# A change to a kernel

A Trainium2 kernel in raw Bass for eight cores. Each change is traced through the code before it is run; then its result is given, and at the end why.

## The inputs

From the reference program:

~~~python
D_MODEL = 1024
BATCH = 1
SEQ = 1024
DEPTH = 1
CHUNK = 64
PLE_DIM = 256
RET_HEADS = 4
RET_QK_DIM = 64
RET_V_DIM = 128
RET_ROT_BASE = 10000.0
ATT_Q_HEADS = 8
ATT_KV_HEADS = 2
ATT_HEAD_DIM = 64
WINDOW = 128
WINDOW_CHUNKS = WINDOW // CHUNK
ROPE_THETA = 500000.0
ROPE_DIM = ATT_HEAD_DIM // 4
D_FF = 2816
CONV_WIDTH = 3
LN_EPS = 1e-5
RMS_EPS = 1e-6
NEG_INF = -1e30
ALPHA = (2.0 * DEPTH) ** 0.25
BETA = (8.0 * DEPTH) ** -0.25
RET_Q_W = RET_HEADS * RET_QK_DIM
RET_V_W = RET_HEADS * RET_V_DIM
ATT_Q_W = ATT_Q_HEADS * ATT_HEAD_DIM
ATT_KV_W = ATT_KV_HEADS * ATT_HEAD_DIM
IN_WIDTHS = (RET_Q_W, RET_Q_W, RET_V_W, RET_V_W, ATT_Q_W, ATT_KV_W, ATT_KV_W)
IN_SCALES = (1.0, 1.0, BETA, 1.0, 1.0, 1.0, BETA)
IN_SPLITS = tuple(int(s) for s in np.cumsum(IN_WIDTHS)[:-1])
IN_COLS = sum(IN_WIDTHS)
MIX_WIDTH = RET_V_W + ATT_Q_W
kernel_name = "hybrid_retention_swa_sink_layer"
_drawn_inputs = setup_inputs
def setup_inputs(seed: int = 0) -> dict:
    key = jax.random.key(seed)
    ks = jax.random.split(key, 16)
    def nrm(k, shape, scale):
        return jax.random.normal(k, shape, jnp.float32) * scale
    x = nrm(ks[0], (BATCH, SEQ, D_MODEL), 1.0)
    p = nrm(ks[1], (DEPTH, BATCH, SEQ, PLE_DIM), 1.0)
    positions = (jax.random.randint(ks[2], (BATCH, 1), 0, 4096, jnp.int32)
                 + jnp.arange(SEQ, dtype=jnp.int32)[None, :])
    col_scale = jnp.concatenate([jnp.full((w,), s, jnp.float32) for w, s in zip(IN_WIDTHS, IN_SCALES)])
    w_in = nrm(ks[3], (DEPTH, D_MODEL, IN_COLS), D_MODEL ** -0.5) * col_scale
    w_out = nrm(ks[4], (DEPTH, MIX_WIDTH, D_MODEL), MIX_WIDTH ** -0.5 * BETA)
    attn_sinks = nrm(ks[5], (DEPTH, ATT_Q_HEADS), 0.5)
    ln1_g = 1.0 + nrm(ks[6], (DEPTH, D_MODEL), 0.02)
    ln1_b = nrm(ks[7], (DEPTH, D_MODEL), 0.02)
    w_up = nrm(ks[8], (DEPTH, D_MODEL, 2 * D_FF), D_MODEL ** -0.5)
    conv_w = nrm(ks[9], (DEPTH, CONV_WIDTH, 2 * D_FF), CONV_WIDTH ** -0.5)
    conv_b = nrm(ks[10], (DEPTH, 2 * D_FF), 0.02)
    w_down = nrm(ks[11], (DEPTH, D_FF, D_MODEL), D_FF ** -0.5 * BETA)
    ln2_g = 1.0 + nrm(ks[12], (DEPTH, D_MODEL), 0.02)
    ln2_b = nrm(ks[13], (DEPTH, D_MODEL), 0.02)
    w_ple_gate = nrm(ks[14], (DEPTH, D_MODEL, D_MODEL), D_MODEL ** -0.5)
    w_ple_proj = nrm(ks[15], (DEPTH, PLE_DIM, D_MODEL), PLE_DIM ** -0.5)
    return {"x": x, "p": p, "positions": positions, "w_in": w_in, "w_out": w_out,
            "attn_sinks": attn_sinks, "ln1_g": ln1_g, "ln1_b": ln1_b, "w_up": w_up,
            "conv_w": conv_w, "conv_b": conv_b, "w_down": w_down, "ln2_g": ln2_g,
            "ln2_b": ln2_b, "w_ple_gate": w_ple_gate, "w_ple_proj": w_ple_proj}
def setup_inputs(seed=0):
    import zlib
    import numpy as np
    out = dict(_drawn_inputs(seed))
    spreads = {}
    factors = {'attn_sinks': 8.0,
     'ln1_g': 2.9,
     'ln1_b': 3.079,
     'conv_b': 7.234,
     'ln2_g': 3.214,
     'ln2_b': 3.055}
    for name, (base, spread) in spreads.items():
        noise = np.random.default_rng([zlib.crc32(name.encode()), seed]).standard_normal(out[name].shape)
        drawn = base * np.exp(spread * noise) if base else spread * noise
        out[name] = __import__('jax').numpy.asarray(drawn.astype(out[name].dtype))
    for name, factor in factors.items():
        out[name] = (out[name] * factor).astype(out[name].dtype)
    return out
~~~

## The kernel

This version passes the check below. Parts that the changes do not touch are left out, as marked.

~~~python
import itertools
import numpy as np
import concourse.bass as bass
from concourse import mybir
from contextlib import ExitStack
P = 128
CORES = 8
TOKENS = 1024
MODEL = 1024
NK = MODEL // P
CHUNK = 64
RET_HEADS, RET_QK, RET_V = 4, 64, 128
PAIRS = RET_HEADS // 2
Q_HEADS, KV_HEADS, HEAD = 8, 2, 64
GROUP = Q_HEADS // KV_HEADS
FF = 2816
NF = FF // P
ROPE_DIM = HEAD // 4
HALF_R, HALF_A = RET_QK // 2, ROPE_DIM // 2
ALPHA = 2.0 ** 0.25
LN_EPS, RMS_EPS = 1e-5, 1e-6
HALO = 2
QW = P + HALO
WIN = 2 * P
Q0 = WIN - QW
PRE_T = TOKENS // P - 2
W = 512
MASKED = -1e30
WARM_UP = 8
ANGLE_MAGIC = 1.5 * 2.0 ** 23
TWO_PI = (6.28125, 1.9340515136718750e-3, 1.2551362e-6)
PI_BELOW = 3.1415925
EXCHANGE = [(d + HALF_A) % ROPE_DIM if d < ROPE_DIM else d for d in range(32)]
A_FREQ_R, A_FREQ_A, A_FREQ_PRE = 0, 1, 2
A_END = A_FREQ_PRE + HALF_R
B_QDEC = 0
B_KDEC = B_QDEC + PAIRS * QW
B_KDEC_PRE = B_KDEC + RET_HEADS
B_SDEC = B_KDEC_PRE + PRE_T * RET_HEADS
B_IDENT = B_SDEC + PAIRS
B_DECAY = B_IDENT + P
B_DECAY_H = B_DECAY + RET_HEADS * P
B_END = B_DECAY_H + RET_HEADS * HALO
C_PREV_MASK, C_HALO_KEEP = 0, 1
S_SINK, S_SINK_H, S_LN1 = 2, 6, 8
S_END = S_LN1 + 2 * NK
UNIT = 2048
SLOTS = 14
PREVIOUS = ["xT0", "xT1", "xT2", "x0", "x1", "x2"]
OTHERS = ["xw", "rk_hi", "x0_hi", "x1_hi", "x2_hi", "kx"]
GATES = 4
UNITS = ["rk", "xw", "rk_hi", "akv", "rq", "aq0", "aq1", "rg0", "rg1", "rv0", "rv1", "xT0", "xT1", "xT2", "x0", "x0_hi",
         "x1", "x1_hi", "x2", "x2_hi", "kx", "out3", "out0", "out1", "out2"]
LEAD = ["rk", "akv"]
LEAD_CUTS = (0, 1, 2, 4, 6, NK)
SLOT = {"akv": 0, "rq": 1, "aq0": 2, "aq1": 3, "rg0": 4, "rg1": 5, "xT0": 6, "xT1": 7, "rk": 8, "rv0": 9, "rv1": 10,
        "rk_hi": 11, "xw": 12, "xT2": 13, "x0": 0, "x1": 1, "x2": 2, "x0_hi": 3, "x1_hi": 4, "x2_hi": 5, "kx": 6, "out3": 7,
        "out0": 8, "out1": 11, "out2": 13}
TURNS = [0, 3, 1, 4, 2, 5, 6, 9, 10, 8]
GATE_HI = [12, 7, 13, 11]
# ... lines 61 to 63 left out
GATE_PARTS = 4
GATE_FROM = 4
# ... lines 66 to 69 left out
    SLOT[_u] = _ring.pop(0)
# ... lines 71 to 73 left out
SHARED = [u for u in UNITS if u not in PREVIOUS + OTHERS + LEAD] + ["ple"]
def build(nc, lead, xw, x_units, w_units, cst_a_in, cst_q_in, cst_b_in, small_in, pos_in, conv_in, ln2, pT_in, out):
    fp32, f32r = mybir.dt.float32, mybir.dt.float32r
    ALU, ACT, AX = mybir.AluOpType, mybir.ActivationFunctionType, mybir.AxisListType
    ctx = ExitStack()
    with ctx:
        offsets = {}
        place = {"next": nc.sbuf_base + (-nc.sbuf_base) % 64}
        def sb(name, shape, dt=fp32):
            t = nc.alloc_sbuf_tensor_at(name, [P] + list(shape), dt, offset=place["next"])
            offsets[t.name] = place["next"]
            size = 4 * int(np.prod(shape))
            place["next"] += size + (-size) % 32
            assert place["next"] <= nc.sbuf_top, name
            return t
        def over(name, first, shape, dt=fp32):
            return nc.alloc_sbuf_tensor_at(name, [P] + list(shape), dt, offset=offsets[first.name])
        def sem(name):
            return ctx.enter_context(nc.semaphore(name))
        slots = [sb(f"slot{j}", [UNIT]) for j in range(SLOTS)]
        parts = [over(f"part{j}", slots[j], [UNIT], f32r) for j in range(SLOTS)]
        rk_hi, rk_lo = parts[SLOT["rk_hi"]][:, :], parts[SLOT["rk"]][:, :]
        xT = slots[SLOT["xw"]][:, :].rearrange("p (k t) -> p k t", k=NK)
        cst_a, cst_b = sb("cst_a", [A_END]), sb("cst_b", [B_END])
        small = sb("small", [S_END])
# ... lines 99 to 101 left out
        minus_half, eps_rms, eps_ln = sb("minus_half", [1]), sb("eps_rms", [1]), sb("eps_ln", [1])
        res, res_sq = sb("res", [NK, QW]), sb("res_sq", [NK, QW])
        mixT, hT = sb("mixT", [NK, QW]), sb("hT", [NK, QW])
        rstd1, bias_h, halo = sb("rstd1", [QW]), sb("bias_h", [NK]), sb("halo", [NK, HALO])
        newton = sb("newton", [QW])
        pT = sb("pT", [2, P])
        ple_w = over("ple_w", res, [UNIT])
        assert offsets[res.name] + 4 * UNIT <= offsets[mixT.name]
        x_hi = [over("x_hi0", res, [UNIT], f32r), over("x_hi1", mixT, [UNIT], f32r)]
        first_half = place["next"]
        xT2_hi = sb("xT2_hi", [UNIT], f32r)
        tall_hi = {"xT0": x_hi[0][:, :], "xT1": x_hi[1][:, :], "xT2": xT2_hi[:, :]}
        flat_hi = {f"x{j}": parts[SLOT[f"x{j}_hi"]][:, :] for j in range(3)}
        N_TRIG = 2 * WIN + PRE_T * HALF_R
        posi, pos = sb("posi", [WIN + PRE_T], mybir.dt.int32), sb("pos", [WIN + PRE_T])
# ... lines 117 to 127 left out
        k_pre = sb("k_pre", [PRE_T, RET_HEADS * RET_QK])
        k_hi = over("k_hi", rk_raw, [PRE_T, RET_HEADS * RET_QK], f32r)
        assert offsets[rk_raw.name] + 4 * PRE_T * RET_HEADS * RET_QK <= offsets[rkT.name]
        k_lo = over("k_lo", k_pre, [PRE_T, RET_HEADS * RET_QK], f32r)
        w_sums, w_sum, x_sum = over("w_sums", rq_rot, [4, NK]), over("w_sum", sin, [NK]), over("x_sum", by_sin, [QW])
        kx = slots[SLOT["kx"]][:, :].rearrange("p (k c) -> p k c", k=NK)
        hg = over("hg", k_pre, [NK, QW + 1])
        state_o = sb("state_o", [PAIRS, RET_V])
        k_prev = sb("k_prev", [RET_HEADS * RET_QK])
        score, score_h = sb("score", [RET_HEADS, P]), sb("score_h", [RET_HEADS, HALO])
        probs, probs_h = sb("probs", [2, 4, P]), sb("probs_h", [KV_HEADS, P])
        u0, u_shift = over("u0", probs, [2, QW]), over("u_shift", probs_h, [2])
        probsT, probsT_h = sb("probsT", [2, 4, P]), sb("probsT_h", [KV_HEADS, GROUP * HALO])
        stat = sb("stat", [3, 6, 4])
        y_sq, y_normed, y_rstd = sb("y_sq", [2, 2 * QW]), sb("y_normed", [2, 2 * QW]), sb("y_rstd", [2, 2 * QW])
        k_tables = over("k_tables", y_sq, [2, PRE_T, RET_HEADS, HALF_R])
        assert offsets[y_sq.name] + 4 * 2 * PRE_T * RET_HEADS * HALF_R <= place["next"]
        cos_k, sin_k = k_tables[:, 0, :, :, :], k_tables[:, 1, :, :, :]
        swapped = over("swapped", probs, [2 * WIN + PAIRS * QW])
        rk_sw, rq_sw = swapped[:, 0:2 * WIN], swapped[:, 2 * WIN:2 * WIN + PAIRS * QW]
        place["end"], place["next"] = place["next"], first_half
        conv_ab, g_ff = sb("conv_ab", [2, 2, P]), sb("g_ff", [2, P])
        g_hi, g_lo = sb("g_hi", [4, P], f32r), sb("g_lo", [4, P], f32r)
        down_hi, down_lo = sb("down_hi", [3, MODEL], f32r), sb("down_lo", [3, MODEL], f32r)
        gains = sb("gains", [2, MODEL])
        bn, mean = sb("bn", [2, 6]), sb("mean", [2])
        var2, rstd2 = sb("var2", [1]), sb("rstd2", [1])
        centred, h2 = sb("centred", [MODEL]), sb("h2", [MODEL])
        h2T_hi, h2T_lo = sb("h2T_hi", [NK, P], f32r), sb("h2T_lo", [NK, P], f32r)
        sig, o = sb("sig", [MODEL]), sb("o", [MODEL])
        assert max(place["next"], place["end"]) <= nc.sbuf_top
        gate_hi = [parts[j][:, :] for j in GATE_HI]
        ident = cst_b[:, B_IDENT:B_DECAY]
        decayT = cst_b[:, B_DECAY:B_DECAY_H].rearrange("p (h i) -> p h i", h=RET_HEADS)
        decayT_h = cst_b[:, B_DECAY_H:B_END].rearrange("p (h i) -> p h i", h=RET_HEADS)
        q_decay = cst_b[:, B_QDEC:B_KDEC].rearrange("p (n i) -> p n i", n=PAIRS)
        k_decay = cst_b[:, B_KDEC:B_KDEC_PRE]
        k_decay_pre = cst_b[:, B_KDEC_PRE:B_SDEC].rearrange("p (t h) -> p t h", t=PRE_T)
        state_decay = cst_b[:, B_SDEC:B_IDENT]
        prev_mask, halo_keep = small[:, C_PREV_MASK:C_PREV_MASK + 1], small[:, C_HALO_KEEP:C_HALO_KEEP + 1]
        sink, sink_h = small[:, S_SINK:S_SINK_H], small[0:GROUP * HALO, S_SINK_H:S_LN1]
        ln1_g, ln1_b = small[:, S_LN1:S_LN1 + NK], small[:, S_LN1 + NK:S_END]
        trig_r = (cos[:, 0:WIN], sin[:, 0:WIN])
        trig_a = (cos[:, WIN:2 * WIN], sin[:, WIN:2 * WIN])
        trig_pre = tuple(t[:, 2 * WIN:N_TRIG].rearrange("p (t f) -> p t f", t=PRE_T) for t in (cos, sin))
        banks = [ctx.enter_context(nc.psum_tensor(f"bank{j}", [P, W], fp32)) for j in range(8)]
        def bank(j):
            return banks[j][:, :]
        U_BANK, D_BANK, T_BANK, GATE_BANK = ((6, 7), (0, 2)), (3, 1), (6, 7, 1, 2), (0, 3, 6)
        OUT_BANK, GROUPS = (0, 7, 6), (slice(0, 3), slice(3, 6), slice(6, NK))
        Z_TILES = (slice(0, 2), slice(2, 5), slice(5, NK))
        Z_LAST = Z_TILES[-1]
        PIECES = (slice(0, W), slice(W, 2 * W - P), slice(2 * W - P, 2 * W))
        def before(u):
            return next((v for v in reversed(UNITS[:UNITS.index(u)]) if SLOT[v] == SLOT[u]), None)
        landed = {u: sum(SLOT[v] == SLOT[u] and v not in OTHERS + LEAD for v in UNITS[:n + 1])
                  for n, u in enumerate(UNITS)}
        def unit(u, shape, buffer=slots):
            t = buffer[SLOT[u]][:, :]
            return t.rearrange("p (a b) -> p a b", a=shape[0]) if len(shape) == 2 else \
                t.rearrange("p (a b c) -> p a b c", a=shape[0], b=shape[1])
        unit_in = [sem(f"unit_in{j}") for j in range(SLOTS)]
        lead_in = {u: [sem(f"{u}_in{j}") for j in range(len(LEAD_CUTS) - 1)] for u in ("rk", "xw", "akv")}
        cst_a_s, cst_q_s, cst_b_s, pos_s, small_s, conv_s, pT_s, gains_s = (
            sem(n) for n in ("cst_a", "cst_q", "cst_b", "pos", "small", "conv", "pT", "gains"))
        out_s = sem("out")
        filled, alpha_s = sem("filled"), sem("alpha")
        angle_s, sine_s = sem("angle"), sem("sine")
        proj_rk, proj_ak, proj_rq, proj_aq, proj_v, proj_rg = (
            sem("proj_" + n) for n in ("rk", "ak", "rq", "aq", "v", "rg"))
        raw_rk, raw_ak, raw_rq, raw_aq = (sem("raw_" + n) for n in ("rk", "ak", "rq", "aq"))
        swap_rk, swap_rq = sem("swap_rk"), sem("swap_rq")
        rot_rk, rot_ak, rot_rq, rot_aq = (sem("rot_" + n) for n in ("rk", "ak", "rq", "aq"))
        v_s, v_even_s, silu_s = sem("v"), sem("v_even"), sem("silu")
        rk_hi_s, rk_lo_s, xT_lo_s, x_lo_s, x_hi_s = (
            sem(n) for n in ("rk_hi", "rk_lo", "xT_lo", "x_lo", "x_hi"))
        pre_proj, pre_read, pre_rot, k_hi_s, k_lo_s = (sem(n) for n in ("pre_proj", "pre_read", "pre_rot", "k_hi", "k_lo"))
        kprev_T, kprev_s = sem("kprev_T"), sem("kprev")
        r_score, r_decayed = sem("r_score"), sem("r_decayed")
        a_score, a_max, a_rest, a_exp, a_prob, a_pT, a_pT_s, a_y, a_mix = (
            sem("a_" + n) for n in ("score", "max", "rest", "exp", "prob", "pT", "pT_s", "y", "mix"))
        kx_done, kx_s, own_done, own_s, st_done, st_s = (
            sem(n) for n in ("kx_done", "kx", "own_done", "own", "st_done", "st"))
        r_y, r_sq, r_ms, r_rstd, r_mix = (sem("r_" + n) for n in ("y", "sq", "ms", "rstd", "mix"))
        o_done, r_added = sem("o_done"), sem("r_added")
        l_weights, l_mean, l_x, l_sq, l_var, l_rstd, l_z, l_h, l_halo = (
            sem("l_" + n) for n in ("weights", "mean", "x", "sq", "var", "rstd", "z", "h", "halo"))
        u_done, c_init, c_a, c_done, gelu_s, g_mul, g_hi_s, g_lo_s, down_hi_s, down_lo_s, d_done, d_half = (
            sem(n) for n in ("u_done", "c_init", "c_a", "c_done", "gelu", "g_mul", "g_hi", "g_lo", "down_hi", "down_lo",
                             "d_done", "d_half"))
        ple_s, l_hg, l_h_last, u0_s = (sem(n) for n in ("ple", "l_hg", "l_h_last", "u0"))
        ple_done, centred_d, centred_a = sem("ple_done"), sem("centred_d"), sem("centred_a")
        n_var, n_rstd, n_cg, n_h, n_T, n_hi, n_lo = (
            sem("n_" + n) for n in ("var", "rstd", "cg", "h", "T", "hi", "lo"))
        gate_hi_s, gate_lo_s = sem("gate_hi"), sem("gate_lo")
        gt_done, sig_s, gt_add = (sem(n) for n in ("gt_done", "sig", "gt_add"))
        dve_s, act_s = sem("dve"), sem("act")
        FILLS = 7
        GATE_TASKS = GATES * GATE_PARTS
        QUARTER = MODEL // 4
        def gate_part(q):
            return q // GATE_PARTS, slice(q % GATE_PARTS * (UNIT // GATE_PARTS),
                                          (q % GATE_PARTS + 1) * (UNIT // GATE_PARTS))
        def wait_unit(engine, u):
            engine.wait_ge(unit_in[SLOT[u]], 16 * landed[u])
        def lead_tile(u, j):
            a, b = LEAD_CUTS[j:j + 2]
            return slots[SLOT[u]][:, a * WIN:b * WIN]
        def lead_part(u, j):
            a, b = LEAD_CUTS[j:j + 2]
            flat, at = (xw, 0) if u == "xw" else (lead, LEAD.index(u) * P * UNIT)
            return flat[at + a * P * WIN:at + b * P * WIN].rearrange("(p c) -> p c", p=P)
        def flat_block(k, t):
            j, at = divmod((k * PRE_T + t) * P, UNIT)
            return j, slice(at, at + P)
        FLAT_READ = [max(k for k in range(NK) for t in range(PRE_T) if flat_block(k, t)[0] == j) + 1 for j in range(3)]
        def last_use(u):
            kind = u.rstrip("0123456789")
            j = int(u[len(kind):] or 0)
            return {"rk": (pre_proj, PRE_T), "rk_hi": (pre_proj, PRE_T), "xw": (l_x, 1),
                    "akv": (proj_v, 1), "rq": (proj_rq, 1), "aq": (proj_aq, j + 1), "rg": (proj_rg, j + 1),
                    "rv": (st_done, 1), "kx": (st_done, 1),
                    "xT": (pre_proj, 2 * j + 2),
                    "x": (kx_done, FLAT_READ[j % 3]), "x0_hi": (kx_done, FLAT_READ[0]), "x1_hi": (kx_done, FLAT_READ[1]),
                    "x2_hi": (kx_done, FLAT_READ[2]),
                    "out": (o_done, (1, 2, 2, 3)[j % 4]),
                    "up": (u_done, 2 * j + 2), "down": (down_lo_s, 2 * j + 2)}[kind]
        block = ctx.enter_context(nc.Block())
        @block.sync
        def _(sp):
            def load(u):
                if before(u):
                    sp.wait_ge(*last_use(before(u)))
                src = x_units[PREVIOUS.index(u)] if u in PREVIOUS else w_units[SHARED.index(u)]
                sp.dma_start(slots[SLOT[u]][:, :], src).then_inc(unit_in[SLOT[u]], 16)
            for j in range(len(LEAD_CUTS) - 1):
                sp.dma_start(lead_tile("rk", j), lead_part("rk", j)).then_inc(lead_in["rk"][j], 16)
                if j % 2:
                    sp.dma_start(lead_tile("akv", j), lead_part("akv", j)).then_inc(lead_in["akv"][j], 16)
                if j == 2:
                    sp.dma_start(posi[:, :], pos_in).then_inc(pos_s, 16)
                    sp.dma_start(cst_a[:, :], cst_a_in).then_inc(cst_a_s, 16)
            load("rq")
            sp.dma_start(cst_b[:, 0:B_IDENT], cst_q_in).then_inc(cst_q_s, 16)
            for u in ("aq0", "aq1", "rg0", "rg1"):
                load(u)
            sp.dma_start(small[:, :], small_in).then_inc(small_s, 16)
            sp.dma_start(cst_b[:, B_IDENT:B_END], cst_b_in).then_inc(cst_b_s, 16)
            for u in UNITS[UNITS.index("rv0"):UNITS.index("kx")]:
                if u not in OTHERS:
                    load(u)
            sp.dma_start(pT[:, :, :], pT_in).then_inc(pT_s, 16)
            sp.dma_start(conv[:, :, :], conv_in).then_inc(conv_s, 16)
            for u in UNITS[UNITS.index("out3"):]:
                if u == f"up{NF // 2}":
                    sp.wait_ge(o_done, 3)
                    sp.dma_start(gains[:, :, :], ln2).then_inc(gains_s, 16)
                load(u)
            sp.wait_ge(l_var, 1)
            sp.wait_ge(l_h, Z_LAST.start)
            sp.wait_ge(l_h_last, 1)
            sp.dma_start(ple_w[:, :], w_units[SHARED.index("ple")]).then_inc(ple_s, 16)
            for n, cols in enumerate(PIECES):
                sp.wait_ge(gt_add, n + 1)
                sp.dma_start(out[:, cols], o[:, cols]).then_inc(out_s, 16)
            sp.wait_ge(out_s, 16 * len(PIECES))
        @block.tensor
        def _(pe):
            mm = nc.tensor.matmul
            def three(dst, a_hi, a_lo, b_hi, b_lo, first, last):
                mm(dst, a_hi, b_hi, start=first, stop=False)
                mm(dst, a_hi, b_lo, start=False, stop=False)
                return mm(dst, a_lo, b_hi, start=False, stop=last)
            def columns(dst, w, x):
                for k in range(NK):
                    last = mm(dst, w(k), x(k), start=k == 0, stop=k == NK - 1)
                return last
            def tokens(dst, x, w):
                for k in range(NK):
                    last = mm(dst, x(k), w(k), start=k == 0, stop=k == NK - 1)
                return last
            def window(k):
                return xT[:, k, :]
            def queries(k):
                return xT[:, k, Q0:WIN]
# ... lines 313 to 316 left out
            RK_BANK = (0, 7)
            def lead_piece(u, k):
                if k in LEAD_CUTS:
                    pe.wait_ge(lead_in[u][LEAD_CUTS.index(k)], 16)
# ... lines 321 to 336 left out
            def project(u, dst, done):
                wait_unit(pe, u)
                w = unit(u, (NK, 256))
                for n in range(2):
                    last = columns(dst[:, n * QW:(n + 1) * QW], lambda k: w[:, k, n * P:(n + 1) * P], queries)
                last.then_inc(done, 1)
# ... lines 343 to 377 left out
            def transpose(dst, src, rows=P):
                return nc.tensor.transpose(dst, src, ident[0:rows, 0:rows])
# ... lines 380 to 390 left out
            PRE_BANK = (7, 0)
# ... lines 392 to 460 left out
            def retention_out(h):
                return bank(1 + h // 2)[:, (h % 2) * QW:(h % 2 + 1) * QW]
            def values_of(block, h):
                return rv[:, block, h * RET_V:(h + 1) * RET_V]
# ... lines 465 to 480 left out
            OUT_TILES = [range(g.start, g.stop) for g in GROUPS]
            def out_part(n, heads, first, last):
                for k in heads:
                    for m in OUT_TILES[n]:
                        w = unit(f"out{m // 2}", (NK, 256))
                        i = m - OUT_TILES[n][0]
                        ins = mm(bank(OUT_BANK[n])[:, i * QW:(i + 1) * QW], w[:, k, (m % 2) * P:(m % 2 + 1) * P],
                                 mixT[:, k, :], start=first and k == heads[0] and i == 0,
                                 stop=last and k == heads[-1] and m == OUT_TILES[n][-1], skip_group_check=True)
                return ins
# ... lines 491 to 545 left out
                def high(half):
                    cols = slice(half * W, (half + 1) * W)
                    mm(bank(D_BANK[half]), g_hi[:, f % 4, :], down_hi[:, f % 3, cols], start=False, stop=False,
                       skip_group_check=True)
                    mm(bank(D_BANK[half]), g_hi[:, f % 4, :], down_lo[:, f % 3, cols], start=False, stop=False,
                       skip_group_check=True)
                def low(half):
                    cols = slice(half * W, (half + 1) * W)
                    if half == 0:
                        pe.wait_ge(g_lo_s, f + 1)
                    return mm(bank(D_BANK[half]), g_lo[:, f % 4, :], down_hi[:, f % 3, cols], start=False,
                              stop=f == NF - 1, skip_group_check=True)
# ... lines 558 to 565 left out
            def residual():
                pe.wait_ge(alpha_s, 1)
                for k in range(NK):
                    mm(bank(D_BANK[k // 4])[:, (k % 4) * P:(k % 4 + 1) * P], hT[:, k, HALO:QW], alpha_ident[:, :],
                       start=k % 4 == 0, stop=False, skip_group_check=True)
# ... lines 571 to 578 left out
            def embed(parts):
                for q, k in parts:
                    dst = bank(4 + q // 2)[:, q % 2 * QUARTER:(q % 2 + 1) * QUARTER]
                    last = mm(dst, pT[:, k, :], ple_rows[:, k, q * QUARTER:(q + 1) * QUARTER], start=k == 0, stop=k == 1)
                return last
            EMBED = [(q, k) for q in range(4) for k in range(2)]
# ... lines 585 to 592 left out
            def turn(q):
                pe.wait_ge(n_h, q + 1)
                for i in range(2):
                    last = transpose(bank(T_BANK[q])[:, i * P:(i + 1) * P],
                                     h2[:, q * QUARTER + i * P:q * QUARTER + (i + 1) * P])
                last.then_inc(n_T, 1)
            def gate_columns(k, piece):
                return slice((k % 2) * MODEL + piece.start, (k % 2) * MODEL + piece.stop)
            def gate_high_rows(n, k):
                dst = bank(GATE_BANK[n])[:, 0:PIECES[n].stop - PIECES[n].start]
                cols = gate_columns(k, PIECES[n])
                if n == 0 and k % 2 == 0:
                    pe.wait_ge(n_hi, k // 2 + 1)
                mm(dst, h2T_hi[:, k, :], gate_hi[k // 2][:, cols], start=k == 0, stop=False)
                mm(dst, h2T_hi[:, k, :], parts[SLOT[f"gate{k // 2}"]][:, cols], start=False, stop=False)
            def gate_low_rows(n, k):
                dst = bank(GATE_BANK[n])[:, 0:PIECES[n].stop - PIECES[n].start]
                if n == 0 and k % 4 == 0:
                    pe.wait_ge(n_lo, k // 4 + 1)
                return mm(dst, h2T_lo[:, k, :], gate_hi[k // 2][:, gate_columns(k, PIECES[n])], start=False,
                          stop=k == NK - 1)
            turn(0)
            turn(1)
            embed(EMBED[7:]).then_inc(ple_done, 1)
            pe.wait_ge(gate_lo_s, GATE_TASKS)
            for k in range(4):
                gate_high_rows(0, k)
            turn(2)
            turn(3)
            for k in range(4):
                gate_low_rows(0, k)
            for k in range(4, NK):
                gate_high_rows(0, k)
            for k in range(4, NK):
                last = gate_low_rows(0, k)
            last.then_inc(gt_done, 1)
            for n in range(1, len(PIECES)):
                for k in range(NK):
                    gate_high_rows(n, k)
                for k in range(NK):
                    last = gate_low_rows(n, k)
                last.then_inc(gt_done, 1)
        @block.scalar
        def _(act):
            A = nc.scalar.activation
            steps = {"n": 0}
            def copy(dst, src):
                return A(dst, src, ACT.Copy)
            def split_hi(dst, u):
                act.wait_ge(unit_in[SLOT[u]], 16 * landed[u])
                return copy(dst, slots[SLOT[u]][:, :])
            for j in range(len(LEAD_CUTS) - 1):
                act.dma_start(lead_tile("xw", j), lead_part("xw", j)).then_inc(lead_in["xw"][j], 16)
                if j % 2 == 0:
                    act.dma_start(lead_tile("akv", j), lead_part("akv", j)).then_inc(lead_in["akv"][j], 16)
            act.wait_ge(filled, 1)
            copy(newton[:, 0:P], ones_rms[:, :])
            def swap(dst, src, done):
                for at in (0, RET_QK):
                    for a, b in ((at, at + HALF_R), (at + HALF_R, at)):
                        act.dma_start(dst[a:a + HALF_R, :], src[b:b + HALF_R, :]).then_inc(done, 16)
            for j in range(len(LEAD_CUTS) - 1):
                act.wait_ge(lead_in["rk"][j], 16)
            copy(rk_hi, slots[SLOT["rk"]][:, :]).then_inc(rk_hi_s, 1)
            for n in range(PAIRS):
                act.wait_ge(proj_rk, n + 1)
                copy(rk_raw[:, n, :], bank((0, 7)[n])[:, 0:WIN]).then_inc(raw_rk, 1)
            act.wait_ge(proj_ak, 1)
            copy(ak_raw[:, :], bank(1)[:, 0:WIN]).then_inc(raw_ak, 1)
            act.wait_ge(proj_v, 1)
            copy(av[:, :, :].rearrange("p b e -> p (b e)"), bank(2)[:, 0:256]).then_inc(v_s, 1)
            act.wait_ge(raw_rk, 2)
            swap(rk_sw, rk_raw[:, :, :].rearrange("p n t -> p (n t)"), swap_rk)
# ... lines 666 to 668 left out
            act.wait_ge(proj_rq, 1)
            copy(rq_raw[:, :, :].rearrange("p n t -> p (n t)"), bank(4)[:, 0:2 * QW]).then_inc(raw_rq, 1)
            for j in range(2):
                act.wait_ge(proj_aq, j + 1)
                copy(aq_raw[:, 2 * j:2 * j + 2, :].rearrange("p n t -> p (n t)"), bank(6 + j)[:, 0:2 * QW])\
                    .then_inc(raw_aq, 1)
                if j == 0:
# ... lines 676 to 678 left out
            def tall_split(j):
                split_hi(tall_hi[f"xT{j}"], f"xT{j}").then_inc(x_hi_s, 1)
            tall_split(0)
            def flat_split(j):
                act.wait_ge(*last_use(before(f"x{j}_hi")))
                split_hi(flat_hi[f"x{j}"], f"x{j}").then_inc(x_hi_s, 1)
            def exps(n, src, dst, rows, blocks):
                act.wait_ge(a_max, n + 1)
                act.wait_ge(a_rest, n // 2 + 1)
                for b in range(blocks):
                    A(dst[0:rows, b, :], src[0:rows, b * P:(b + 1) * P], ACT.Exp, bias=stat[0:rows, n, 1, b:b + 1],
                      scale=HEAD ** -0.5, accum_out=stat[0:rows, n, 2, b:b + 1])
                A(stat[0:rows, n, 4, 0:blocks], stat[0:rows, n, 3, 0:blocks], ACT.Exp).then_inc(a_exp, 1)
# ... lines 692 to 696 left out
            act.wait_ge(proj_v, 2)
            copy(rv[:, 0, :], bank(3)).then_inc(v_s, 1)
            for j in range(2):
                flat_split(j)
            act.wait_ge(proj_v, 3)
            copy(rv[:, 1, :], bank(4)).then_inc(v_s, 1)
            flat_split(2)
            for j in range(2):
# ... lines 705 to 707 left out
            for e in range(2):
                act.wait_ge(a_pT, e + 1)
                copy(probsT[:, e, :, :].rearrange("p b q -> p (b q)"), bank(1 + e)).then_inc(a_pT_s, 1)
            act.wait_ge(a_pT, 3)
            copy(probsT_h[:, :, :].rearrange("p g q -> p (g q)"), bank(3)[:, 0:16]).then_inc(a_pT_s, 1)
            for t in range(PRE_T):
                act.wait_ge(pre_rot, t + 1)
                copy(k_hi[:, t, :], k_pre[:, t, :]).then_inc(k_hi_s, 1)
            act.wait_ge(a_y, 1)
            for e in range(2):
                copy(mixT[:, 4:8, HALO + e * CHUNK:HALO + (e + 1) * CHUNK],
                     bank(4)[:, e * 256:(e + 1) * 256].rearrange("p (c i) -> p c i", c=GROUP))
            copy(mixT[:, 4:8, 0:HALO], bank(5)[:, 0:8].rearrange("p (c i) -> p c i", c=GROUP)).then_inc(a_mix, 1)
            def take_kx(k):
                act.wait_ge(kx_done, k + 1)
                copy(kx[:, k, :], bank((7, 0)[k % 2])[:, 0:256]).then_inc(kx_s, 1)
            for k in range(NK):
                take_kx(k)
# ... lines 726 to 742 left out
            def rsqrt(y, v, eps):
                A(y, v, ACT.Ln, bias=eps).then_inc(act_s, 1)
                steps["n"] += 1
                act.wait_ge(act_s, steps["n"])
                return A(y, y, ACT.Exp, scale=-0.5)
# ... lines 748 to 750 left out
            for n, tiles in enumerate(GROUPS):
                act.wait_ge(r_added, n + 1)
                A(res_sq[:, tiles, :].rearrange("p m t -> p (m t)"), res[:, tiles, :].rearrange("p m t -> p (m t)"),
                  ACT.Square).then_inc(l_sq, 1)
            act.wait_ge(l_var, 1)
# ... lines 756 to 761 left out
            def down_split(f):
                if f % 2 == 0:
                    wait_unit(act, f"down{f // 2}")
                if f >= 3:
                    act.wait_ge(d_done, f - 2)
                copy(down_hi[:, f % 3, :], unit(f"down{f // 2}", (2, MODEL))[:, f % 2, :]).then_inc(down_hi_s, 1)
            def conv_first(f, part):
                if f == 0:
                    act.wait_ge(u0_s, part + 1)
                act.wait_ge(u_done, 2 * f + part + 1)
                if f >= 2 and part == 0:
                    act.wait_ge(g_mul, f - 1)
                par = conv[:, f, part * 4:part * 4 + 4]
                u = bank(U_BANK[f % 2][part]) if f else u0[:, part, :]
                A(conv_ab[:, f % 2, part, :], u[:, HALO:QW], ACT.Identity,
                  scale=par[:, 2:3], bias=par[:, 3:4]).then_inc(c_init, 1)
            def gate_high(q):
                j, cols = gate_part(q)
                wait_unit(act, f"gate{j}")
                copy(gate_hi[j][:, cols], slots[SLOT[f"gate{j}"]][:, cols]).then_inc(gate_hi_s, 1)
            down_split(0)
            for f in range(NF):
                conv_first(f, 0)
                act.wait_ge(c_a, f + 1)
                A(conv_ab[:, f % 2, 0, :], conv_ab[:, f % 2, 0, :], ACT.Gelu_apprx_tanh).then_inc(gelu_s, 1)
                conv_first(f, 1)
                if f < NF - 1:
                    down_split(f + 1)
                if GATE_FROM <= f < GATE_FROM + GATE_TASKS:
                    gate_high(f - GATE_FROM)
            for q in range(4):
                act.wait_ge(n_T, q + 1)
                copy(h2T_hi[:, 2 * q:2 * q + 2, :].rearrange("p k t -> p (k t)"), bank(T_BANK[q])[:, 0:QUARTER])\
                    .then_inc(n_hi, 1)
            for n, piece in enumerate(PIECES):
                act.wait_ge(gt_done, n + 1)
                A(sig[:, piece], bank(GATE_BANK[n])[:, 0:piece.stop - piece.start], ACT.Sigmoid).then_inc(sig_s, 1)
        @block.vector
        def _(dve):
            V = nc.vector
            steps = {"n": 0}
            def own(ins):
                ins.then_inc(dve_s, 1)
                steps["n"] += 1
            def settle():
                dve.wait_ge(dve_s, steps["n"])
            def split_lo(dst, src, hi):
                return V.tensor_tensor(dst, src, hi.bitcast(fp32), ALU.subtract)
            def unit_lo(u, hi):
                return split_lo(parts[SLOT[u]][:, :], slots[SLOT[u]][:, :], hi)
            dve.wait_ge(pos_s, 16)
            dve.wait_ge(cst_a_s, 16)
            own(V.tensor_copy(pos[:, :], posi[:, :]))
            settle()
            own(V.tensor_scalar(sin[:, 0:WIN], pos_w, cst_a[:, A_FREQ_R:A_FREQ_R + 1], None, ALU.mult))
            own(V.tensor_scalar(sin[:, WIN:2 * WIN], pos_w, cst_a[:, A_FREQ_A:A_FREQ_A + 1], None, ALU.mult))
# ... lines 818 to 841 left out
            dve.wait_ge(proj_rk, 2)
            split_lo(rk_lo, slots[SLOT["rk"]][:, :], rk_hi).then_inc(rk_lo_s, 1)
            dve.wait_ge(sine_s, 2)
            own(V.tensor_tensor(cos[:, :], cos[:, :], cos[:, :], ALU.mult))
            settle()
            own(V.tensor_scalar(cos[:, :], cos[:, :], -2.0, 1.0, ALU.mult, ALU.add))
            settle()
            def rotate(raw, swapped, trig, toks, n, products_read=None):
                if products_read is not None:
                    dve.wait_ge(*products_read)
# ... lines 852 to 869 left out
            def tables(view, c):
                shape = [P, PRE_T, RET_HEADS, HALF_R]
                return V.tensor_tensor(view, c.unsqueeze(2).to_broadcast(shape),
                                       k_decay_pre.unsqueeze(3).to_broadcast(shape), ALU.mult)
# ... lines 874 to 897 left out
            def tall_lo(j):
                dve.wait_ge(x_hi_s, j + 1)
                unit_lo(f"xT{j}", tall_hi[f"xT{j}"]).then_inc(xT_lo_s, 1)
            def flat_lo(j):
                dve.wait_ge(x_hi_s, PRE_T // 2 + j + 1)
                unit_lo(f"x{j}", flat_hi[f"x{j}"]).then_inc(x_lo_s, 1)
            def row_max(n, scores, rows, blocks):
                own(V.reduce_max(stat[0:rows, n, 0, 0:blocks], scores[0:rows, :].rearrange("p (b k) -> p b k", k=P),
                                 AX.X))
            def both(j):
                return stat[:, 0:2, j, :], stat[0:GROUP * HALO, 2, j, 0:KV_HEADS]
            def att_max():
                sinks = sink.unsqueeze(1).to_broadcast([P, 2, 4]), sink_h
                for top, snk in zip(both(0), sinks):
                    own(V.scalar_tensor_tensor(out=top, in0=top, scalar=HEAD ** -0.5, in1=snk, op0=ALU.mult,
                                               op1=ALU.max))
                settle()
                for neg, top, count in zip(both(1), both(0), (2, 1)):
                    V.tensor_scalar(neg, top, -1.0, None, ALU.mult).then_inc(a_max, count)
                for rest, snk, top in zip(both(3), sinks, both(0)):
                    V.tensor_tensor(rest, snk, top, ALU.subtract).then_inc(a_rest, 1)
            def att_normalise(n, dst, rows, blocks):
                dve.wait_ge(a_exp, n + 1)
                total = stat[0:rows, n, 5, 0:blocks]
                own(V.tensor_tensor(total, stat[0:rows, n, 2, 0:blocks], stat[0:rows, n, 4, 0:blocks], ALU.add))
                settle()
                own(V.reciprocal(total, total))
                settle()
                V.tensor_tensor(dst, dst, total.unsqueeze(2).to_broadcast([rows, blocks, P]), ALU.mult)\
                    .then_inc(a_prob, 1)
# ... lines 928 to 947 left out
            def pre_lo(t):
                dve.wait_ge(k_hi_s, t + 1)
                split_lo(k_lo[:, t, :], k_pre[:, t, :], k_hi[:, t, :]).then_inc(k_lo_s, 1)
# ... lines 951 to 982 left out
            def row_sums(j):
                wait_unit(dve, f"out{j}")
                own(V.reduce_sum(w_sums[:, j, :], unit(f"out{j}", (NK, 256)), AX.X))
# ... lines 986 to 1006 left out
            def refine(y, v, eps, tmp):
                own(V.scalar_tensor_tensor(out=tmp, in0=y, scalar=-0.5, in1=y, op0=ALU.mult, op1=ALU.mult))
                settle()
                own(V.scalar_tensor_tensor(out=tmp, in0=v, scalar=eps, in1=tmp, op0=ALU.add, op1=ALU.mult))
                settle()
                own(V.scalar_tensor_tensor(out=y, in0=tmp, scalar=1.5, in1=y, op0=ALU.add, op1=ALU.mult))
                settle()
# ... lines 1014 to 1030 left out
            def with_gain(n):
                tiles = GROUPS[n]
                shape = [P, tiles.stop - tiles.start, QW]
                dve.wait_ge(r_added, n + 1)
                V.tensor_tensor(hg[:, tiles, 0:QW], res[:, tiles, :], ln1_g[:, tiles].unsqueeze(2).to_broadcast(shape),
                                ALU.mult).then_inc(l_hg, 1)
# ... lines 1037 to 1048 left out
            def by_tile(x):
                return x.unsqueeze(2).to_broadcast([P, NK, HALO])
# ... lines 1051 to 1053 left out
            for n, tiles in enumerate(Z_TILES):
# ... lines 1055 to 1061 left out
                if n == 1:
                    settle()
                    V.tensor_tensor(hT[:, :, 0:HALO], halo[:, :, :], by_tile(bias_h[:, :]), ALU.add)\
                        .then_inc(l_halo, 1)
            dve.wait_ge(l_z, len(Z_TILES))
            V.tensor_tensor(hT[:, Z_LAST, HALO:QW], res[:, Z_LAST, HALO:QW],
                            ln1_b[:, Z_LAST].unsqueeze(2).to_broadcast([P, NK - Z_LAST.start, P]), ALU.add)\
# ... lines 1069 to 1082 left out
            def down_rest(f):
                dve.wait_ge(down_hi_s, f + 1)
                split_lo(down_lo[:, f % 3, :], unit(f"down{f // 2}", (2, MODEL))[:, f % 2, :], down_hi[:, f % 3, :])\
                    .then_inc(down_lo_s, 1)
            def conv_taps(f, part):
                dve.wait_ge(c_init, 2 * f + part + 1)
                par = conv[:, f, part * 4:part * 4 + 4]
                c = conv_ab[:, f % 2, part, :]
                for back in (1, 2):
                    u = (bank(U_BANK[f % 2][part]) if f else u0[:, part, :])[:, HALO - back:QW - back]
                    last = V.scalar_tensor_tensor(out=c, in0=u, scalar=par[:, 2 - back:3 - back], in1=c, op0=ALU.mult,
                                                  op1=ALU.add)
                    if back == 1:
                        own(last)
                        settle()
                last.then_inc((c_a, c_done)[part], 1)
# ... lines 1099 to 1111 left out
            def gate_low(q):
                j, cols = gate_part(q)
                dve.wait_ge(gate_hi_s, q + 1)
                split_lo(parts[SLOT[f"gate{j}"]][:, cols], slots[SLOT[f"gate{j}"]][:, cols], gate_hi[j][:, cols])\
                    .then_inc(gate_lo_s, 1)
# ... lines 1117 to 1128 left out
            settle()
            V.tensor_scalar(var2[:, :], mean[:, 1:2], LN_EPS, None, ALU.add).then_inc(n_var, 1)
            dve.wait_ge(gains_s, 16)
            for half in range(2):
                for q in (2 * half, 2 * half + 1):
                    cols = slice(q * QUARTER, (q + 1) * QUARTER)
                    V.scalar_tensor_tensor(out=centred[:, cols],
                                           in0=bank(D_BANK[half])[:, q % 2 * QUARTER:(q % 2 + 1) * QUARTER],
                                           scalar=mean[:, 0:1], in1=gains[:, 0, cols], op0=ALU.subtract, op1=ALU.mult)\
                        .then_inc(n_cg, 1)
                if half == 0:
                    dve.wait_ge(n_rstd, 1)
                for q in (2 * half, 2 * half + 1):
                    cols = slice(q * QUARTER, (q + 1) * QUARTER)
                    dve.wait_ge(n_cg, q + 1)
                    V.scalar_tensor_tensor(out=h2[:, cols], in0=centred[:, cols], scalar=rstd2[:, :],
                                           in1=gains[:, 1, cols], op0=ALU.mult, op1=ALU.add).then_inc(n_h, 1)
            for q in range(4):
                dve.wait_ge(n_hi, q + 1)
                last = split_lo(h2T_lo[:, 2 * q:2 * q + 2, :].rearrange("p k t -> p (k t)"),
                                bank(T_BANK[q])[:, 0:QUARTER],
                                h2T_hi[:, 2 * q:2 * q + 2, :].rearrange("p k t -> p (k t)"))
                if q % 2:
                    last.then_inc(n_lo, 1)
            dve.wait_ge(ple_done, 1)
            for n, piece in enumerate(PIECES):
# ... lines 1155 to 1160 left out
        def _(pool):
            G = nc.gpsimd
            fills = [(ones_rms[:, :], 1.0 / RET_V), (akT[:, :, :], 0.0), (rqT[:, :, :, :], 0.0),
                     (ones_ln[:, :], 1.0 / MODEL), (minus_half[:, :], -0.5),
                     (eps_rms[:, :], RMS_EPS), (eps_ln[:, :], LN_EPS)]
            for dst, value in fills:
                G.memset(dst, value).then_inc(filled, 1)
            pool.wait_ge(filled, FILLS)
            pool.wait_ge(cst_b_s, 16)
            G.tensor_scalar(alpha_ident[:, :], ident, ALPHA, None, ALU.mult).then_inc(alpha_s, 1)
            pool.wait_ge(alpha_s, 1)
            def split_lo(dst, src, hi):
                return G.tensor_tensor(dst, src, hi.bitcast(fp32), ALU.subtract)
            def unit_lo(u, hi):
                return split_lo(parts[SLOT[u]][:, :], slots[SLOT[u]][:, :], hi)
            pool.wait_ge(v_s, 1)
            G.tensor_copy(v_even[0:CHUNK, :], av[0:CHUNK, 1, :]).then_inc(v_even_s, 1)
            G.tensor_copy(v_even[CHUNK:P, :], av[CHUNK:P, 0, :]).then_inc(v_even_s, 1)
            pool.wait_ge(v_even_s, 2)
            pool.wait_ge(n_var, 1)
            G.tensor_tensor(rstd2[:, :], var2[:, :], minus_half[:, :], ALU.pow).then_inc(n_rstd, 1)
def constants():
    a = np.zeros((P, A_END), np.float64)
# ... lines 1184 to 1209 left out
def kernel(x, p, positions, w_in, w_out, attn_sinks, ln1_g, ln1_b, w_up, conv_w, conv_b,
# ... lines 1211 to 1218 left out
    def by_partition(w):
        return w.reshape(-1, P, w.shape[1]).transpose(1, 0, 2).reshape(P, -1)
# ... lines 1221 to 1233 left out
    def cut(w):
        return np.concatenate([w[:, i * WIN:j * WIN].reshape(-1) for i, j in itertools.pairwise(LEAD_CUTS)])
# ... lines 1236 to 1249 left out
    ln2 = a(np.tile(np.stack([np.asarray(t)[0] for t in (ln2_g, ln2_b)]), (P, 1, 1)))
# ... lines 1251 to 1254 left out
    for c in range(CORES):
        t0 = c * P
        before, window = x_all[t0:t0 + PRE_T * P], x_all[t0 + PRE_T * P:t0 + front + P]
        x_units = [by_partition(before[j * 256:(j + 1) * 256].T) for j in range(PRE_T // 2)] + \
                  list(before.reshape(PRE_T, P, NK, P).transpose(1, 2, 0, 3).reshape(P, 3, UNIT).transpose(1, 0, 2))
        core = np.zeros((P, 2), np.float32)
        core[:, C_PREV_MASK], core[:, C_HALO_KEEP] = (MASKED, 0.0) if c == 0 else (0.0, 1.0)
        in_maps.append({
# ... lines 1263 to 1265 left out
            "pos_in": a(np.concatenate([np.tile(pos_all[t0 + PRE_T * P:t0 + front + P], (P, 1)),
# ... lines 1267 to 1271 left out
    args = {n: nc.dram_tensor(n, t.shape, mybir.dt.from_np(t.dtype), kind="ExternalInput").ap()
            for n, t in in_maps[0].items()}
    args["out"] = nc.dram_tensor("out", (P, MODEL), mybir.dt.float32, kind="ExternalOutput").ap()
# ... lines 1275 to 1278 left out
~~~

## The check

Each version is built for the chip and then run in the instruction-level simulator with its race detector on. The run must end, and the outputs must be finite and agree with the reference within bounds. A version can fail by a data race, a semaphore race, a deadlock, NaN or inf, wrong values, a read of memory that it has not written, or a refusal by the build. The simulator fills memory that was never written with NaN and refuses most reads of bytes that still belong to an earlier tile.

## Change 1, to the kernel above

~~~diff
--- before.py
+++ after.py
@@ -153,6 +153,7 @@
         bn, mean = sb("bn", [2, 6]), sb("mean", [2])
         var2, rstd2 = sb("var2", [1]), sb("rstd2", [1])
         centred, h2 = sb("centred", [MODEL]), sb("h2", [MODEL])
+        h2T = over("h2T", res_sq, [NK, P])
         h2T_hi, h2T_lo = sb("h2T_hi", [NK, P], f32r), sb("h2T_lo", [NK, P], f32r)
         sig, o = sb("sig", [MODEL]), sb("o", [MODEL])
         assert max(place["next"], place["end"]) <= nc.sbuf_top
@@ -217,8 +218,8 @@
                              "d_done", "d_half"))
         ple_s, l_hg, l_h_last, u0_s = (sem(n) for n in ("ple", "l_hg", "l_h_last", "u0"))
         ple_done, centred_d, centred_a = sem("ple_done"), sem("centred_d"), sem("centred_a")
-        n_var, n_rstd, n_cg, n_h, n_T, n_hi, n_lo = (
-            sem("n_" + n) for n in ("var", "rstd", "cg", "h", "T", "hi", "lo"))
+        n_var, n_rstd, n_cg, n_h, n_T, n_hi, n_lo, n_raw = (
+            sem("n_" + n) for n in ("var", "rstd", "cg", "h", "T", "hi", "lo", "raw"))
         gate_hi_s, gate_lo_s = sem("gate_hi"), sem("gate_lo")
         gt_done, sig_s, gt_add = (sem(n) for n in ("gt_done", "sig", "gt_add"))
         dve_s, act_s = sem("dve"), sem("act")
@@ -226,8 +227,8 @@
         GATE_TASKS = GATES * GATE_PARTS
         QUARTER = MODEL // 4
         def gate_part(q):
-            return q // GATE_PARTS, slice(q % GATE_PARTS * (UNIT // GATE_PARTS),
-                                          (q % GATE_PARTS + 1) * (UNIT // GATE_PARTS))
+            first = q % GATE_PARTS * (UNIT // GATE_PARTS)
+            return q // GATE_PARTS, slice(first, first + (PIECES[0], PIECES[1])[q % 2].stop - q % 2 * W)
         def wait_unit(engine, u):
             engine.wait_ge(unit_in[SLOT[u]], 16 * landed[u])
         def lead_tile(u, j):
@@ -626,12 +627,16 @@
             for k in range(4, NK):
                 last = gate_low_rows(0, k)
             last.then_inc(gt_done, 1)
-            for n in range(1, len(PIECES)):
-                for k in range(NK):
-                    gate_high_rows(n, k)
-                for k in range(NK):
-                    last = gate_low_rows(n, k)
-                last.then_inc(gt_done, 1)
+            for k in range(NK):
+                gate_high_rows(1, k)
+            for k in range(NK):
+                last = gate_low_rows(1, k)
+            last.then_inc(gt_done, 1)
+            pe.wait_ge(n_raw, 4)
+            for k in range(NK):
+                last = mm(bank(GATE_BANK[2])[:, 0:P], h2T[:, k, :],
+                          slots[SLOT[f"gate{k // 2}"]][:, gate_columns(k, PIECES[2])], start=k == 0, stop=k == NK - 1)
+            last.then_inc(gt_done, 1)
         @block.scalar
         def _(act):
             A = nc.scalar.activation
@@ -793,6 +798,10 @@
                 act.wait_ge(n_T, q + 1)
                 copy(h2T_hi[:, 2 * q:2 * q + 2, :].rearrange("p k t -> p (k t)"), bank(T_BANK[q])[:, 0:QUARTER])\
                     .then_inc(n_hi, 1)
+            for q in range(4):
+                act.wait_ge(n_lo, q // 2 + 1)
+                copy(h2T[:, 2 * q:2 * q + 2, :].rearrange("p k t -> p (k t)"), bank(T_BANK[q])[:, 0:QUARTER])\
+                    .then_inc(n_raw, 1)
             for n, piece in enumerate(PIECES):
                 act.wait_ge(gt_done, n + 1)
                 A(sig[:, piece], bank(GATE_BANK[n])[:, 0:piece.stop - piece.start], ACT.Sigmoid).then_inc(sig_s, 1)
~~~

### Trace

1. The diff, hunk by hunk.
- `h2T = over("h2T", res_sq, [NK, P])` is a new fp32 view of the bytes of `res_sq`.
- A new semaphore `n_raw` is added to the `n_` group.
- `gate_part` now gives slices of 512 columns for even `q` and a shorter length for odd `q`. It steers `gate_high` (scalar) and `gate_low` (vector).
- On the tensor engine, the loop over pieces 1 and 2 becomes piece 1 as it was. Then come `pe.wait_ge(n_raw, 4)` and eight plain matmuls into `GATE_BANK[2]` from `h2T` and the `gate` slots.
- On the scalar engine, four new copies go from `T_BANK[q]` into `h2T`, gated by `n_lo` and counted by `n_raw`.

2. Slices of `gate_part`. `PIECES` is 0:512, 512:896, 896:1024, set in `build` before `gate_part` is defined, and `UNIT // GATE_PARTS` is 512.
- q=0: first 0, length 512 - 0, giving 0:512.
- q=1: first 512, length 896 - 512 = 384, giving 512:896.
- q=2: 1024:1536.
- q=3 (q=15 is the same, in unit 3): 1536:1920.

Columns 896:1024 and 1920:2048 of each slot are therefore split by neither engine.

3. Does any reader still use the unsplit columns as high or low parts? `gate_columns(k, PIECES[0])` is 0:512 or 1024:1536. For `PIECES[1]` it is 512:896 or 1536:1920. Both lie inside the split slices, in `gate_hi` and in `parts[SLOT["gate.."]]`. Piece 2 now reads `slots[SLOT[f"gate{k // 2}"]]` at 896:1024 or 1920:2048. Those bytes still hold the raw DMA data, because `gate_low` overwrites only `cols`. The coverage is exact.

4. Is the raw gate data ordered before the new matmul? `gate_high` runs `wait_unit(act, f"gate{j}")`, then increments `gate_hi_s`. `gate_low` waits `gate_hi_s` at q + 1 and increments `gate_lo_s`. The tensor engine has `pe.wait_ge(gate_lo_s, GATE_TASKS)`, that is 16, before its first gate matmul. The four landings are thus behind it by a chain of waits, and the task count is unchanged at 16.

5. The bytes of `h2T`. `res` and `res_sq` take 8 * 130 * 4 = 4160 bytes each, a multiple of 32. Relative to `res`, `res_sq` spans 4160 to 8320 and `h2T` spans 4160 to 8256, so it fits. However, `ple_w = over("ple_w", res, [UNIT])` spans 0 to 8192, so `h2T` lies on live embedding weights. Question: can a scalar copy overwrite `ple_w` before `embed` reads it?

6. Write ranges of the new copies, 1024 bytes each: q=0 4160:5184, q=1 5184:6208, q=2 6208:7232, q=3 7232:8256. `embed` reads `ple_rows[:, k, q * QUARTER:...]`. The line that makes `ple_rows` is left out; a `[2, MODEL]` view of `ple_w` puts the k=1 row at 4096:8192. The order of `EMBED` is (0,0), (0,1), ..., (3,0), (3,1), so `embed(EMBED[7:])` is (3,1) alone, reading 7168:8192.

7. The first copies, q=0 and q=1, need `n_lo` at 1. That follows the vector split for q=1, hence `n_hi` at 2 and `n_T` at 2, the last transpose of `turn(1)`. `embed(EMBED[7:])` is issued after `turn(1)` and may still be running then. The copies reach byte 6208 at most, and (3,1) begins at 7168, so they do not meet. The other seven parts are not called after `turn(0)` in the printed calls. Any call to them stands in the left-out lines ahead of it, earlier on the same queue. The Trainium skill's TensorE page says that matmuls start and complete in program order. An `n_T` increment attached to a transpose therefore follows the completion of those earlier parts.

8. The last copies, q=2 and q=3, do overlap (3,1): 7168:7232 and 7232:8192. They wait `n_lo` at 2, which needs the vector split of q=3, then `n_hi` at 4, then `n_T` at 4 from `turn(3)`. `turn(2)` and `turn(3)` are issued after the embed, so by the same completion order (3,1) has finished. The overlap is safe.

9. Older users of these bytes. The load of `ple_w` is issued after `sp.wait_ge(l_var, 1)`, `sp.wait_ge(l_h, Z_LAST.start)` and `sp.wait_ge(l_h_last, 1)`, and it signals `ple_s`. The tensor engine's wait on `ple_s` falls in left-out lines. The passing embed needs that wait to have its weights, so the DMA write precedes the embed and therefore the copies. The overlay `x_hi0` on `res` belongs to the early projection. No printed tail line names `res_sq` again.

10. PSUM under the second copies. `T_BANK` is (6, 7, 1, 2). The vector engine reads banks 6 and 7 before its first `n_lo` and banks 1 and 2 before its second. The scalar copies q=0,1 wait for 1 and q=2,3 wait for 2, because `q // 2 + 1` gives 1, 1, 2, 2. Scalar and vector thus never read the same transposed bank through these new lines. While the scalar engine reads 6 and 7, the vector engine may be on 1 and 2, and the tensor engine may write 1 and 2 (turns) or 0 and 3 (pieces). All are different banks.

11. Bank 6 is also `GATE_BANK[2]`. Could the new matmul overwrite the transpose before the second copy? `pe.wait_ge(n_raw, 4)` stands before the eight matmuls, and `n_raw` reaches 4 only after all four copies complete. The vector read of bank 6 is behind `n_lo` 1, which those copies waited for. The first matmul has `start=k == 0`, so the bank's old written bits are cleared, and `stop` falls at k=7. Banks 7, 1 and 2 have no printed writer between the turns and the copies.

12. Deadlock? The scalar engine takes its four high copies, then waits `n_lo` 1 and 2. The vector engine needs only `n_hi` 1 to 4 for these. The tensor engine issues `turn(2)` and `turn(3)` before its first `n_lo` wait; between `turn(1)` and `turn(2)` stand `embed(EMBED[7:])`, the wait for `gate_lo_s` and `gate_high_rows(0, 0..3)`, and the last need `n_hi` 1 and 2. Next, `n_raw` needs only the scalar copies, which stand before the `gt_done` waits. Piece 0's sigmoid is delayed but waits on nothing later than itself. No cycle appears.

13. Semaphore counts. `n_raw` has one producer, four ordered increments and one wait at the total. `gt_done` still rises three times: piece 0, piece 1, piece 2. The vector engine alone raises `n_lo`, twice, and extra waiters consume nothing. One more name brings the printed count to about 140, below the 256 on the core, of which some are reserved.

14. Legality and values. The stationary operand `h2T[:, k, :]` is [128, 128] fp32, the moving operand is [128, 128] fp32, and the output is 128 fp32 columns in one bank. `columns` and `residual` already multiply fp32 operands. The copy reads fp32 PSUM and writes fp32 SBUF on ScalarE, and 2 * 128 = 256 columns match `QUARTER`. The sum over k of `h2T` times raw weights is the full product that the three split terms approximated.

15. Weighing. The left-out lines hide the calls of `gate_low` and the early embeds, but nothing printed contradicts them. The riskiest access is the scalar write of `h2T` over `ple_w`. It is closed by `act.wait_ge(n_lo, q // 2 + 1)`, which places the overlapping q=2,3 copies after `turn(3)` and so after the embed. The reuse of bank 6 is closed by `pe.wait_ge(n_raw, 4)`. No fault was found, so the forecast is a pass.

Verdict before the run: it passes the check (chance of passing: 90 in 100).

### Result

The version passed the check. It also gave the right result on a Trainium2 chip.

## Why change 1 passed

A near version failed with a data race:

~~~text
PsumBankConflict: PSUM bank conflict (core 0): Activation READ(bank6) and the earlier DVE READ(bank6) both use PSUM bank 6, partitions 0-31, and nothing orders them: the earlier instruction is DVE instruction #360 and engine Activation is only synchronized with DVE instructions through #359.
Prior Instruction I-2920 : DVE TensorTensor out=[dt.float32r@h2T_lo_153_set:[[1024, 128], [1, 256]]] in=[dt.float32@bank6_set:[[512, 128], [1, 256]], dt.float32@h2T_hi_152_set:[[1024, 128], [1, 256]]] op=AluOpType.subtract 
[cut]
~~~

From that version to this one:

~~~diff
--- before.py
+++ after.py
@@ -800,4 +800,5 @@
                     .then_inc(n_hi, 1)
             for q in range(4):
+                act.wait_ge(n_lo, q // 2 + 1)
                 copy(h2T[:, 2 * q:2 * q + 2, :].rearrange("p k t -> p (k t)"), bank(T_BANK[q])[:, 0:QUARTER])\
                     .then_inc(n_raw, 1)
~~~

The place where this change could most easily break is the second read of the transposed banks. The vector engine's `split_lo` reads `bank(T_BANK[q])` for `h2T_lo`, and the new scalar copies into `h2T` read the same banks 6, 7, 1 and 2. The Trainium skill's PSUM page says that two engines on one bank and quadrant collide even when both only read, so the reads need a wait between them.

`act.wait_ge(n_lo, q // 2 + 1)` supplies it. The vector engine raises `n_lo` after its splits for q=1 and q=3, so the copies for banks 6 and 7 wait for 1 and those for banks 1 and 2 wait for 2.

The near version lacks only that line. Its message names an Activation read of bank 6 against DVE instruction #360, the TensorTensor subtract into `h2T_lo` from bank 6, with Activation synchronized only through #359. That is the q=0 split against a new copy.

The other risks close too. `pe.wait_ge(n_raw, 4)` keeps the piece 2 matmuls off bank 6 until the copies have finished and `h2T` is complete. `gate_part` leaves columns 896:1024 and 1920:2048 of each gate slot raw, exactly what those matmuls read.

The trace in hindsight. The forecast was right. Step 10 decided it: it listed the banks, gave the wait values 1, 1, 2, 2 and kept scalar and vector reads apart, which is the conflict that the near version's message reports. Step 11 closed the reuse of bank 6.

The code does correct one remark. Step 7 says that the embed may still be running when the first copies start. By then the scalar queue has passed `act.wait_ge(n_T, q + 1)` up to 4 in its four high copies, and that count follows `turn(3)` and so the embed. For the same reason, the turns that step 10 lets write banks 1 and 2 during the new copies are already over. Step 15's overlap with `ple_w` is likewise closed by that order, even without the `n_lo` wait. The verdict does not change. The column slices, the byte ranges 4160 to 8256 for `h2T` and 0 to 8192 for `ple_w`, and the semaphore counts recount the same.

Steps 6, 7 and 9 rested on left-out lines: the view `ple_rows`, the earlier embed calls and the wait on `ple_s`. Step 15 leaned on unseen calls of `gate_low`. The clean run settles these doubts for the simulator, and the right result on the chip was reported separately.

To carry over. When a change adds a second engine's read of a PSUM bank that another engine already reads, check for a wait between the two reads on the completion of the earlier one, since reads of one bank and quadrant collide as well.
